# A change to a kernel

A Trainium2 kernel in Tile. Each change is traced through the code before it is run; then its result is given, and at the end why.

## The inputs

From the reference program:

~~~python
D_MODEL = 1024
BATCH = 1
SEQ = 1024
DEPTH = 2
RNN_WIDTH = 1024
RNN_BLOCKS = 16
RNN_CONV = 4
LRU_C = 8.0
NSA_HEADS = 16
NSA_KV_HEADS = 4
HEAD_DIM = 64
GQA_REP = NSA_HEADS // NSA_KV_HEADS
CMP_BLOCK = 32
CMP_STRIDE = 16
CMP_HIDDEN = 128
SLC_BLOCK = 64
SLC_TOPK = 4
WINDOW = 256
Q_CHUNK = 64
FORCE_BONUS = 1.0e4
ROPE_THETA = 500000.0
ROPE_DIM = HEAD_DIM // 4
SC_WIDTH = D_MODEL
SC_CONV = 3
D_FF = 2816
FFN_CONV = 3
EPS = 1e-6
NEG = -1e30
AB_SPLITS = (RNN_WIDTH, RNN_WIDTH, NSA_HEADS * HEAD_DIM) + (NSA_KV_HEADS * HEAD_DIM,) * 6 + (3 * NSA_HEADS,)
AB_IN = sum(AB_SPLITS)
AB_MIX = RNN_WIDTH + NSA_HEADS * HEAD_DIM
kernel_name = 'hybrid_rglru_nsa_shortconv_trunk'
~~~

The reference program's inputs, by name, type and shape:

~~~text
x: float32 [1, 1024, 1024]
c: float32 [1, 1024]
mod_w: float32 [2, 1024, 6144]
mod_b: float32 [2, 6144]
norm_mix_pre: float32 [2, 1024]
norm_mix_post: float32 [2, 1024]
norm_ffn_pre: float32 [2, 1024]
norm_ffn_post: float32 [2, 1024]
ab_w_in: float32 [1, 1024, 4656]
ab_conv_w: float32 [1, 4, 1024]
ab_conv_b: float32 [1, 1024]
lru_w_r: float32 [1, 16, 64, 64]
lru_b_r: float32 [1, 1024]
lru_w_i: float32 [1, 16, 64, 64]
lru_b_i: float32 [1, 1024]
lru_lam: float32 [1, 1024]
cmp_pe_k: float32 [1, 32, 64]
cmp_pe_v: float32 [1, 32, 64]
cmp_wk1: float32 [1, 2048, 128]
cmp_wk2: float32 [1, 128, 64]
cmp_wv1: float32 [1, 2048, 128]
cmp_wv2: float32 [1, 128, 64]
ab_w_out: float32 [1, 2048, 1024]
sc_w_in: float32 [1, 1024, 3072]
sc_conv_w: float32 [1, 3, 1024]
sc_conv_b: float32 [1, 1024]
sc_w_out: float32 [1, 1024, 1024]
ffn_w_gate: float32 [2, 1024, 2816]
ffn_w_up: float32 [2, 1024, 2816]
ffn_conv_w: float32 [2, 3, 2816]
ffn_conv_b: float32 [2, 2816]
ffn_w_down: float32 [2, 2816, 1024]
~~~

## The kernel

This version passes the check below. Parts that the changes do not touch are left out, as marked.

~~~python
import math
from contextlib import ExitStack
import itertools
import numpy as np
import concourse.bass as bass
import concourse.tile as tile
from concourse import mybir
from concourse._compat import with_exitstack
FT = mybir.dt.float32
FR = mybir.dt.float32r
BF = mybir.dt.bfloat16
AF = mybir.ActivationFunctionType
OP = mybir.AluOpType
# ... lines 14 to 16 left out
T = 1024
D = 1024
NT = 8
# ... lines 20 to 22 left out
FF = 2816
NF = FF // 128
NCMP = 64
NBLK = 16
# ... lines 27 to 29 left out
def _col_layout():
    lay, off = {}, 0
    for name, n in (("c", 8), ("mod_b0", 48), ("mod_b1", 48),
# ... lines 33 to 37 left out
                    ("ident", 128), ("wk2", 128), ("wv2", 64),
# ... lines 39 to 44 left out
def _unit_order():
    order = []
    def mod(i, *vs):
        return [("mod", i, v, k) for v in vs for k in range(8)]
    for k in range(8):
        order += [("modk", k, h) for h in range(2)]
        order += [("ab", j) for j, after in zip((24, 25, 36), (1, 2, 3)) if after == k]
    later = mod(0, 2, 4, 3)
# ... lines 53 to 55 left out
    ab += [("ab", 0), ("ab", 8)]
    for j in range(7):
        ab += [("ab", j + 1), ("lru", j), ("ab", 9 + j)]
    ab += [("lru", 7), ("ab", 30), ("ab", 31)]
    for n, u in enumerate(ab):
        order.append(u)
        if u[0] == "ab" and later and n > 0:
            order.append(later.pop(0))
    order.extend(later)
# ... lines 65 to 103 stand in the diff
    def __init__(self, ctx, tc, aps, stop_after=None, dbg=None):
        self.ctx, self.tc, self.nc = ctx, tc, tc.nc
        self.aps = aps
        self.stop_after = stop_after
        self.dbg = dbg or {}
    def pool(self, name, bufs=1, **kw):
        return self.tc.tile_pool(name=name, bufs=bufs, reuse_waits="tile", **kw)
    def col(self, name, j=0, n=1):
        o = COL[name][0] + j
        return self.colt[:, o:o + n]
    def pool_sub(self, out, a, b):
        self.nc.gpsimd.tensor_tensor(out, a, b, op=OP.subtract)
    def pool_add(self, out, a, b):
        self.nc.gpsimd.tensor_tensor(out, a, b, op=OP.add)
    def w_init(self, ns, nw):
        self.ns, self.nw = ns, nw
        self.w_next = 0
        self.w_st, self.w_hl = {}, {}
        self.w_dma_n = 0
        self.w_done = set()
        self.w_split_n = 0
        self.w_used = set()
# ... lines 126 to 130 left out
        same = [k for k in range(i) if self.w_first(k) == self.w_first(i)]
        n = self.n0 if self.w_first(i) else self.ns
        return len(same) < n or same[-n] in self.w_done
    def w_pump(self, ahead):
        upto = min(len(UNITS), self.w_next + ahead)
        while True:
            moved = False
            while self.w_dma_n < len(UNITS) and self.w_room():
# ... lines 139 to 141 left out
                else:
                    st = self.p_w.tile([128, 1024], FT, name="w_st", bufs=self.ns)
                n = 256 if UNITS[i][0] == "lru" else 1024
                self.nc.sync.dma_start(st[:, :n], self.aps["wu"][i][:, :n])
                self.w_st[i] = st
                self.w_dma_n += 1
                moved = True
            while self.w_split_n < upto and self.w_split_n < self.w_dma_n:
                i = self.w_split_n
                if _is_raw(UNITS[i]):
                    self.w_split_n += 1
                    moved = True
                    continue
# ... lines 155 to 162 stand in the diff
                    self.nc.scalar.copy(h3[:, :, :64], s3[:, :, :64])
                    self.pool_sub(h3[:, :, 64:], s3[:, :, :64], h3[:, :, :64].bitcast(FT))
                    self.w_hl[i] = h3
                    self.w_done.add(i)
                    self.w_split_n += 1
                    moved = True
                    continue
                self.nc.scalar.copy(hi, st)
                for c in (slice(0, 512), slice(512, 1024)):
                    self.pool_sub(lo[:, c], st[:, c], hi[:, c].bitcast(FT))
                self.w_hl[i] = (hi.rearrange("p (k n) -> p k n", n=128), lo.rearrange("p (k n) -> p k n", n=128))
# ... lines 174 to 178 left out
    def w_get(self, want, ahead=3):
        i = self.w_next
        assert UNITS[i] == want, (UNITS[i], want)
        self.w_pump(1)
        self.w_next += 1
        self.w_pump(ahead)
        if _is_raw(UNITS[i]):
            return i, self.w_st[i]
        assert i in self.w_hl, (i, want)
        return i, self.w_hl[i]
    def w_free(self, i, pump=0):
        if _is_raw(UNITS[i]):
            self.w_done.add(i)
            self.w_st.pop(i)
        else:
            self.w_hl.pop(i)
        self.w_used.add(i)
        if pump:
            self.w_pump(pump)
    def mod_unit(self, i, v, k):
        nc = self.nc
        ui, st = self.w_get(("mod", i, v, k))
# ... lines 201 to 206 left out
        if k == 7:
            macc = self.macc
# ... lines 209 to 216 left out
    def mods_here(self, limit=99):
        n = 0
        while n < limit and self.w_next < len(UNITS) and _is_mod(UNITS[self.w_next]):
            self.mod_unit(*UNITS[self.w_next][1:])
            n += 1
            if n % 8 == 5 and self.mod_due:
                self.mod_due.pop()()
        if self.mod_due:
            self.mod_due.pop()()
    def mod_col(self, gain, i, v):
        c = self.p_sm.tile([128, 8], FT, name="rowc", bufs=2)
        self.nc.vector.scalar_tensor_tensor(c, self.modc[:, i, v * 8:v * 8 + 8], 1.0, self.col(gain, 0, 8), op0=OP.add, op1=OP.mult)
        return c
    def row(self, out, gain, i, v):
        nc = self.nc
        c = self.mod_col(gain, i, v)
        for h in range(2):
            ps = self.ps1()
            for k in range(4):
                nc.tensor.transpose(ps[:, k * 128:(k + 1) * 128], c[:, 4 * h + k:4 * h + k + 1].to_broadcast([128, 128]), self.ident)
            nc.scalar.copy(out[:, h * 512:(h + 1) * 512], ps)
    def rstd(self, x, junk):
        nc = self.nc
        v = self.p_sm.tile([128, 1], FT, name="rs_v", bufs=8)
        nc.scalar.activation(junk, x, AF.Square, accum_out=v)
        nc.vector.tensor_scalar(v, v, 1.0 / D, EPS, op0=OP.mult, op1=OP.add)
        r = self.p_sm.tile([128, 1], FT, name="rs_r", bufs=8)
        nc.gpsimd.tensor_tensor(r, v, self.mhalf, op=OP.pow)
        return r
    def bnd1(self, tt, rowG, src, dst, x, last=False):
# ... lines 247 to 253 stand in the diff
        nc.sync.dma_start(dst[s, :], x)
# ... lines 255 to 274 stand in the diff
        for k in range(8):
            for st, mv in ((hi, self.hh), (hi, self.hl), (lo, self.hh)):
                for h in halves:
                    self.nc.tensor.matmul(ps[:m, h, :], st[:, k, :m], mv[h][:, k, :],
                                          start=(n == 0), stop=(n == 23))
                n += 1
# ... lines 281 to 295 stand in the diff
        else:
            nc.scalar.copy(y, p)
            self.y_has.add(tt)
    def split(self, hi, lo, x, eng="pool", act=True):
        if act:
            self.nc.scalar.copy(hi, x)
        else:
            self.nc.vector.tensor_copy(hi, x)
        if eng == "pool":
# ... lines 305 to 315 stand in the diff
        self.ident = self.colt[:, o:o + 128]
        self.win = self.p_c.tile([128, 384], FT, name="win")
        self.mhalf = self.p_c.tile([128, 1], FT, name="mhalf")
        nc.vector.memset(self.mhalf, -0.5)
        self.modc = self.p_c.tile([128, 2, 48], FT, name="modc")
        self.cact = self.p_c.tile([128, 8], FT, name="cact")
        self.w_init(3, 5)
        self.d_x = [self.p_d.tile([T, D], FT, name=f"d_x{i}") for i in range(3)]
        self.d_q = self.p_d.tile([NH, 2, HD, T], FT, name="d_q")
        self.d_k = self.p_d.tile([2, NG, 2, HD, T], FT, name="d_k")
# ... lines 326 to 339 stand in the diff
            for k, f in self.dbg.items():
                nc.sync.dma_start(aps[k], f(self))
    def mixer_ab_in(self, es, es_kv):
        nc, tc, aps = self.nc, self.tc, self.aps
        p_ps = es.enter_context(self.pool("psA", 4, space=PSUM))
        p_h = es.enter_context(self.pool("hA", side="right"))
        p_ac = es_kv.enter_context(self.pool("attc"))
        self.vcmp = p_ac.tile([128, NG, 2, HD], FR, name="vcmp")
        self.gates = p_ac.tile([128, NT, 48], FT, name="gates")
        self.sel = p_ac.tile([128, NG, NT, NBLK], FT, name="sel")
        self.psbig = lambda: p_ps.tile([128, 2, 512], FT, name="mm")
        self.ps1 = lambda: p_ps.tile([128, 2, 512], FT, name="mm")[:, 0, :]
        h_hi = p_h.tile([128, 8, T], FR, name="hh")
        h_lo = p_h.tile([128, 8, T], FR, name="hl")
        self.hh, self.hl = ([x[:, :, h * 512:(h + 1) * 512] for h in range(2)] for x in (h_hi, h_lo))
        flat = lambda ps: ps.rearrange("p a b -> p (a b)")
        two = ("t1", "t2")
        mkbig = lambda p, two: lambda name, dt=FT: p.tile([128, 1024], dt, name=name, bufs=2 if name in two else 1)
        with self.pool("wkA0") as p:
            xs = []
            xt = p.tile([128, 8, T], FT, name="xt")
            self.new_macc = lambda v: self.p_sm.tile([128, D], FT, name="macc", bufs=1)
            self.p_w0, self.n0 = p, 2
            for tt in range(NT):
                xs.append(p.tile([128, D], FT, name="xs", bufs=8))
                nc.sync.dma_start(xs[tt], aps["x"][tt * 128:(tt + 1) * 128, :])
# ... lines 366 to 373 left out
            A = p.tile([128, 8], FT, name="A0")
            mb = self.col("mod_b0", 0, 16)
            gain = self.col("mix_pre0", 0, 8)
            opened, ks, mas, wait = {}, [], {}, []
# ... lines 378 to 388 left out
            def mod_k(k, h, ui, w):
# ... lines 390 to 411 left out
                wait.append(k)
            def h_k(k):
                sc, sh = A[:, k:k + 1], self.modc[:, 0, k:k + 1]
                hf = p.tile([128, D], FT, name="xs", bufs=8)
# ... lines 416 to 443 left out
            while UNITS[self.w_next][0] == "modk" or len(opened) < 3:
                while len(wait) > 1:
                    h_k(wait.pop(0))
                next_unit()
            while wait:
                h_k(wait.pop(0))
# ... lines 450 to 486 left out
        def unit(want, m=128):
            ui, w = self.w_get(want)
            ps = self.psbig()
            self.proj(w, ps, m)
            self.w_free(ui)
            return ps
        def step():
            self.tick += 1
            run_due()
            self.mods_here()
# ... lines 497 to 506 left out
        for nm in ("wk2", "wv2"):
# ... lines 508 to 595 left out
        ui, _, ps = opened[GATES]
# ... lines 597 to 658 left out
            def trans():
                ps = self.psbig()
                psf = ps.rearrange("p a (b n) -> p (a b) n", n=128)
                for tt in range(NT):
                    nc.tensor.transpose(psf[:, tt, :], sT[:, tt * 128:(tt + 1) * 128], self.ident)
                sm = big("t5")
                s4 = sm.rearrange("p (t s n) -> p t s n", t=NT, s=2)
                s3 = sm.rearrange("p (a n) -> p a n", n=NCMP)
                nc.vector.tensor_tensor(s4, psf.rearrange("p t (s n) -> p t s n", s=2),
                                        cmask[:, :, None, :].to_broadcast([128, NT, 2, NCMP]), op=OP.add)
                mx = p.tile([128, 16], FT, name="cmx")
                nc.vector.tensor_reduce(mx, s3, axis=AX.X, op=OP.max)
                nc.vector.tensor_scalar(mx, mx, -1e29, None, op0=OP.max)
                nc.vector.tensor_tensor(s3, s3, mx[:, :, None].to_broadcast([128, 16, NCMP]), op=OP.subtract)
                nc.scalar.activation(sm, sm, AF.Exp)
                sr = p.tile([128, 16], FT, name="csr")
                nc.vector.tensor_reduce(sr, s3, axis=AX.X, op=OP.add)
                nc.vector.tensor_scalar(sr, sr, 1e-30, None, op0=OP.max)
                nc.vector.reciprocal(sr, sr)
                nc.vector.tensor_tensor(s3, s3, sr[:, :, None].to_broadcast([128, 16, NCMP]), op=OP.mult)
                if j % 2 == 0:
                    imps[g] = p.tile([128, NT, NCMP + 4], FT, name="imp")
                    nc.gpsimd.memset(imps[g], 0.0)
                im = imps[g][:, :, 1:1 + NCMP]
                for s in range(2):
                    nc.vector.tensor_tensor(im, im, s4[:, :, s, :], op=OP.add)
                pg = big("t6")
                g4 = gates.rearrange("p t (h b) -> p t h b", b=3)[:, :, 2 * j:2 * j + 2, 0]
                nc.gpsimd.tensor_tensor(pg.rearrange("p (t s n) -> p t s n", t=NT, s=2), s4,
                                        g4[:, :, :, None].to_broadcast([128, NT, 2, NCMP]), op=OP.mult)
                dst = self.d_pg[g, :, :, 2 * (j % 2):2 * (j % 2) + 2, :].rearrange("t p s n -> p t (s n)")
                nc.sync.dma_start(dst, pg.rearrange("p (t n) -> p t n", t=NT))
                if j % 2 == 1:
                    topk(g)
# ... lines 693 to 757 left out
        def conv(j):
            ps = unit(("ab", j))
            X = flat(ps)
            xc = big("t1")
            cw = lambda k: self.col("ab_cw", k * 8 + j)
            nc.scalar.activation(xc, X, AF.Identity, scale=cw(3), bias=self.col("ab_cb", j))
            for s in (1, 2, 3):
                nc.vector.scalar_tensor_tensor(xc[:, s:], X[:, :T - s], cw(3 - s), xc[:, s:], op0=OP.mult, op1=OP.add)
            xh, xl = big("t2", FR), big("t3", FR)
            self.split(xh, xl, xc)
            step()
            return xc, xh, xl
# ... lines 770 to 775 left out
        def rnn(j, xc, xh, xl, gg):
            ui, bd = self.w_get(("lru", j))
            bh, bl = p.tile([128, 256], FR, name="bdh", bufs=1), p.tile([128, 256], FR, name="bdl", bufs=1)
# ... lines 779 to 791 left out
            th = big("t7")
# ... lines 793 to 807 left out
        nxt = conv(0), gate(0)
        for j in range(7):
            (x, gg), x1 = nxt, conv(j + 1)
            rnn(j, *x, gg)
            nxt = x1, gate(j + 1)
# ... lines 813 to 823 left out
        self.order = [(g, qt) for g in range(NG) for qt in ((0, 4, 1, 5, 2, 6, 3, 7) if g < NG - 1 else (4,0,5,1,6,2,7,3))]
        self.first = self.unit_load(*self.order[0])
    def load_k(self, g):
        ks = []
# ... lines 828 to 840 left out
    def unit_load(self, g, qt):
# ... lines 842 to 847 left out
        return {"g": g, "qt": qt, "q": q.bitcast(FR), "pg": pg, "nk": nk}
    def attention(self, es):
        nc, tc, aps = self.nc, self.tc, self.aps
        p_s = es.enter_context(self.pool("psS", 3, space=PSUM))
        p_t = es.enter_context(self.pool("psT", 3, space=PSUM))
        p_o = es.enter_context(self.pool("psO", space=PSUM))
        p_dn = es.enter_context(self.pool("psD", space=PSUM))
        p2 = es.enter_context(self.pool("att2"))
        p = es.enter_context(self.pool("att"))
        self.junk = lambda: p2.tile([128, D], BF, name="junk")
        mk_pb = lambda: p2.tile([128, 1024], FT, name="pb", bufs=4)
        mk_ol = lambda: p2.tile([64, 4, 128], FT, name="ol", bufs=1)
        mk_of = lambda: p2.tile([128, 2, 128], FT, name="of", bufs=1)
        mk_oc = lambda: p2.tile([128, 2, 2, 128], FR, name="oc", bufs=2)
        for f in (mk_pb, self.junk, mk_ol, mk_of, mk_oc):
            f()
        p2.tile([128, 512], FT, name="dummy", bufs=1)
        self.ps1 = lambda: p_dn.tile([128, 512], FT, name="dn")
        win = self.win
        gates = self.gates.rearrange("p t (h b) -> p t h b", b=3)
# ... lines 868 to 874 stand in the diff
                nc.scalar.copy(y, ps)
                self.y_has.add((tt, h))
        def down_half(tt, h, ws, ah, al, s):
            ps = p_dn.tile([128, 512], FT, name="dn")
            n, last = 0, 3 * len(ws) - 1
            for f, (hi, lo) in enumerate(ws):
                for st, mv in ((ah, hi), (ah, lo), (al, hi)):
                    nc.tensor.matmul(ps, st[:, f, s], mv[:, 4 * h:4 * h + 4, :], start=(n == 0), stop=(n == last))
                    n += 1
            y_half(tt, h, ps)
        rn = {}
        def rn_load(c, tt):
# ... lines 887 to 889 left out
            rn[c, tt] = t.bitcast(FR)
        def filler(c, ws):
            tts = [qt for _, qt in self.order[8 * c:8 * c + 8]]
            rn_load(c, tts[0])
            for n, tt in enumerate(tts):
                if n < 7:
                    rn_load(c, tts[n + 1])
                t = rn.pop((c, tt))
                for h in range(2):
                    yield lambda h=h, t=t, tt=tt: down_half(tt, h, ws, t[:, :, 0, :], t[:, :, 1, :], slice(0, 128))
        def score_steps(st):
# ... lines 901 to 906 left out
            ks = KV[g][0]
            st["P"], st["W"] = [], []
            w0 = max(0, nk - 384)
            nw = nk - w0
            for hp in range(2):
                mx = p.tile([128, 2, 4], FT, name="mx", bufs=3)
                sm = p.tile([128, 2, 2], FT, name="sm", bufs=3)
                for hh in range(2):
                    h = 2 * hp + hh
                    P = mk_pb() if qt >= 4 else p.tile([128, 512], FT, name="ps", bufs=4)
                    W = p.tile([128, 384], FT, name="pw", bufs=8)
                    st["P"].append(P)
                    st["W"].append(W)
                    def scores(h=h, hh=hh, P=P, W=W, mx=mx, sm=sm):
                        prev = -3e38
                        for c0 in range(0, nk, 512):
# ... lines 923 to 926 left out
                            acc = mx[:, hh, c0 // 512:c0 // 512 + 1]
# ... lines 928 to 942 left out
                def norm(hp=hp, sm=sm):
                    nc.vector.reciprocal(sm, sm)
                    nc.vector.tensor_tensor(sm, sm, gates[:, qt, 4 * g + 2 * hp:4 * g + 2 * hp + 2, 1:3], op=OP.mult)
                    for hh in range(2):
                        P, W = st["P"][2 * hp + hh], st["W"][2 * hp + hh]
# ... lines 948 to 950 left out
        def pv_steps(st):
# ... lines 952 to 957 left out
            last = len(items) - 1
            def tr(n):
                kind, k = items[n]
                ps = p_t.tile([128, 4, 128], FT, name="t")
                m = 64 if kind == "c" else 128
                for h in range(4):
                    if kind == "c":
                        src = pg[:, h, :]
                    elif kind == "s":
                        src = st["P"][h][:, k * 128:(k + 1) * 128]
                    else:
                        src = st["W"][h][:, k * 128 - w0:k * 128 - w0 + 128]
# ... lines 970 to 975 left out
                else:
                    lo = p2.tile([128, 4, 128], FR, name="ptl", bufs=3)
                    nc.vector.tensor_tensor(lo, ps, hi.bitcast(FT), op=OP.subtract)
                    tiles[n] = (hi, lo)
            def pv(n):
                kind, k = items[n]
                hi, lo = tiles.pop(n)
# ... lines 983 to 1015 left out
        for _ in score_steps_run(score_steps(cur)):
            pass
        for n, (g, qt) in enumerate(units):
# ... lines 1019 to 1023 left out
            nxt = None
            sc = iter(())
            if n + 1 < len(units):
                if units[n + 1][0] != g:
                    load_k(g + 1)
                nxt = unit_load(*units[n + 1])
                sc = score_steps(nxt)
# ... lines 1031 to 1037 left out
            for _ in pvs:
# ... lines 1039 to 1044 left out
                while done_f < nf and (done_f + 1) * npv <= (k + 1) * nf:
                    f = next(fill[g], None)
# ... lines 1047 to 1049 left out
            for f in sc:
                f()
            ws = [x[1] for x in wsa[g]]
            oc = cur["oc"]
            for h in range(2):
                down_half(qt, h, ws, oc[:, 0], oc[:, 1], slice(0, 128))
            if g == NG - 1:
                if n % 8 == 0:
                    rowG = self.p_sm.tile([128, D], FT, name="macc", bufs=1)
                    self.row(rowG, "mix_post0", 0, 2)
                    bx = self.p_kv.tile([128, 2, T], FT, name="k0", bufs=2)
                if nxt:
                    self.bnd1(qt, rowG, aps["x"], self.d_x[0], bx[:, n % 2, :])
                else:
                    self.last = (qt, rowG)
            cur = nxt
        for x in wsr[NG - 1] + wsa[NG - 1]:
            self.w_free(x[0])
# ... lines 1068 to 1204 stand in the diff
        yield
@with_exitstack
def trunk_kernel(ctx, tc, aps, stop_after=None, dbg=None):
    K(ctx, tc, aps, stop_after, dbg).run()
def _cols_of(v):
    v = np.asarray(v, np.float32)
    return v.reshape(-1, 128).T
def host_arrays(inp):
    f = lambda k: np.asarray(inp[k], np.float32)
# ... lines 1214 to 1218 left out
    for i in range(2):
# ... lines 1220 to 1223 left out
        put(f"ffn_cw{i}", np.concatenate([_cols_of(f("ffn_conv_w")[i, k]) for k in range(3)], 1))
        put(f"ffn_cb{i}", _cols_of(f("ffn_conv_b")[i]))
# ... lines 1226 to 1252 left out
    lru = np.zeros((8, 128, 256), np.float32)
# ... lines 1254 to 1261 left out
    mw, fg, fu, fd = f("mod_w"), f("ffn_w_gate"), f("ffn_w_up"), f("ffn_w_down")
# ... lines 1263 to 1269 left out
        elif u[0] in srcs:
            wu[i] = ktile(srcs[u[0]], u[1])
        elif u[0] in rows:
            wu[i] = rows[u[0]][u[1] * 128:(u[1] + 1) * 128]
        elif u[0] in k1:
# ... lines 1275 to 1283 left out
            wu[i] = ktile((fg if u[0] == "fg" else fu)[u[1]], u[2])
    return {"x": np.ascontiguousarray(f("x")[0]), "cols": cols, "rope": rope, "wu": wu}
def kernel(**inputs):
# ... lines 1287 to 1290 left out
    arrays, aps = {}, {}
    for name, a in host_arrays(inputs).items():
        arrays[f"in_{name}_dram"] = a
        aps[name] = nc.dram_tensor(f"in_{name}_dram", a.shape, mybir.dt.from_np(a.dtype), kind="ExternalInput").ap()
    aps["out"] = nc.dram_tensor("out_0_dram", (T, D), FT, kind="ExternalOutput").ap()
# ... lines 1296 to 1299 left out
~~~

## The check

Each version is built for the chip and then run in the instruction-level simulator with its race detector on. The run must end, and the outputs must be finite and agree with the reference within bounds. A version can fail by a data race, a semaphore race, a deadlock, NaN or inf, wrong values, a read of memory that it has not written, or a refusal by the build. The simulator fills memory that was never written with NaN and refuses most reads of bytes that still belong to an earlier tile. Tile gives a tile its slot at its first write; tiles of one tag take their slots in the order in which the code first writes them, while other ready work may be reordered; a deadlock over slots is found when the kernel is built.

## Change 1, to the kernel above

~~~diff
--- before.py
+++ after.py
@@ -65,39 +65,31 @@
     for g in range(4):
         order += [("abo", 2 * g), ("abo", 2 * g + 1), ("abo", 8 + 2 * g), ("abo", 9 + 2 * g)]
     def ffn(i, mods):
-        for c in range(NF // 2 + 1):
-            if c < NF // 2:
-                for f in (2 * c, 2 * c + 1):
-                    order.extend([("fg", i, f), ("fu", i, f)])
-                    if mods:
-                        order.append(mods.pop(0))
-            if c == NF // 2:
-                order.extend(mods)
-                order.extend(("fd", i, f) for f in range(NF - 4, NF))
-            elif 0 < c < NF // 2 - 1:
-                order.extend([("fd", i, 2 * c - 2), ("fd", i, 2 * c - 1)])
-                if mods:
-                    order.append(mods.pop(0))
+        for f in range(NF):
+            order.extend([("fg", i, f), ("fu", i, f)])
+            if mods and f > 0:
+                order.append(mods.pop(0))
+        for f in range(NF):
+            order.append(("fd", i, f))
+            if mods:
+                order.append(mods.pop(0))
     ffn(0, mod(0, 5) + mod(1, 1, 0))
     mods = mod(1, 2, 4, 3)
-    for c in range(5):
-        if c < 4:
-            for j in (2 * c, 2 * c + 1):
-                for k in (1, 2, 0):
-                    order.append(("sc", 8 * k + j))
-                    if mods:
-                        order.append(mods.pop(0))
-        if c in (1, 2):
-            order.extend([("sco", 2 * c - 2), ("sco", 2 * c - 1)])
-        if c == 4:
-            order.extend(("sco", j) for j in range(4, 8))
+    for c in range(4):
+        for us in ((8 + 2 * c, 16 + 2 * c), (9 + 2 * c, 17 + 2 * c), (2 * c, 2 * c + 1)):
+            order.extend(("sc", u) for u in us)
+            if c + us[0] > 8:
+                order.extend(mods.pop(0) for _ in range(2))
+    order.extend(("sco", j) for j in range(4))
+    order.extend(mods)
+    order.extend(("sco", j) for j in range(4, 8))
     ffn(1, mod(1, 5))
     return order
 UNITS = _unit_order()
 GATES = ("ab", 36)
 N_FIRST = 19
 def _is_raw(u):
-    return u[0] in ("mod", "modk", "lru")
+    return u[0] in ("mod", "modk", "lru", "fg", "fu", "fd", "sc", "sco")
 def _is_mod(u):
     return u[0] == "mod"
 class K:
@@ -155,8 +147,8 @@
                 prev = [k for k in range(i) if not _is_raw(UNITS[k])]
                 if len(prev) >= self.nw and prev[-self.nw] not in self.w_used:
                     break
-                hi = self.p_w.tile([128, 1024], FR, name="w_hi", bufs=self.nw)
-                lo = self.p_w.tile([128, 1024], FR, name="w_lo", bufs=self.nw)
+                hi = self.p_wx.tile([128, 1024], FR, name="w_hi", bufs=self.nw)
+                lo = self.p_wx.tile([128, 1024], FR, name="w_lo", bufs=self.nw)
                 st = self.w_st.pop(i)
                 if UNITS[i] == GATES:
                     h3, s3 = (x.rearrange("p (k n) -> p k n", n=128) for x in (hi, st))
@@ -247,7 +239,7 @@
         nc = self.nc
         s = slice(tt * 128, (tt + 1) * 128)
         nc.sync.dma_start(x, src[s, :])
-        y = self.y[:, tt, :]
+        y = self.y[tt]
         r = self.rstd(y, self.junk())
         nc.vector.tensor_tensor(y, y, rowG, op=OP.mult)
         nc.vector.scalar_tensor_tensor(x, y, r, x, op0=OP.mult, op1=OP.add)
@@ -255,20 +247,6 @@
         if not last:
             r = self.rstd(x, self.junk())
             nc.scalar.activation(y, x, AF.Copy, scale=r)
-    def to_h(self, src, half, A, B, tmp, ks=range(8)):
-        nc = self.nc
-        for k in ks:
-            ps = self.ps1()
-            for q in range(4):
-                nc.tensor.transpose(ps[:, q * 128:(q + 1) * 128], src(4 * half + q)[:, k * 128:(k + 1) * 128], self.ident)
-            hf = tmp()
-            nc.vector.tensor_scalar(hf, ps, A[:, k:k + 1], B[:, k:k + 1], op0=OP.mult, op1=OP.add)
-            hh, hl = self.hh[half][:, k, :], self.hl[half][:, k, :]
-            nc.scalar.copy(hh, hf)
-            if k % 2:
-                self.pool_sub(hl, hf, hh.bitcast(FT))
-            else:
-                nc.vector.tensor_tensor(hl, hf, hh.bitcast(FT), op=OP.subtract)
     def proj(self, w, ps, m=128, halves=(0, 1)):
         hi, lo = w
         n = 0
@@ -281,15 +259,14 @@
     def down(self, tt, ws, acts, ps):
         n, last = 0, 3 * len(ws) - 1
         s = slice(tt * 128, (tt + 1) * 128)
-        for (ah, al), (hi, lo) in zip(acts, ws):
-            for st, mv in ((ah, hi), (ah, lo), (al, hi)):
+        for a, w in zip(acts, ws):
+            for st, mv in ((0, 0), (0, 1), (1, 0)):
                 for h in range(2):
-                    self.nc.tensor.matmul(ps[:, h, :], st[:, s], mv[:, 4 * h:4 * h + 4, :],
-                                          start=(n == 0), stop=(n == last))
+                    self.nc.tensor.matmul(ps[:, h, :], a[:, st, s], w[h][mv], start=(n == 0), stop=(n == last))
                 n += 1
     def y_add(self, tt, ps):
         nc = self.nc
-        y = self.y[:, tt, :]
+        y = self.y[tt]
         p = ps.rearrange("p a b -> p (a b)")
         if tt in self.y_has:
             nc.vector.tensor_tensor(y, p, y, op=OP.add)
@@ -305,11 +282,15 @@
             self.pool_sub(lo, x, hi.bitcast(FT))
         else:
             self.nc.vector.tensor_tensor(lo, x, hi.bitcast(FT), op=OP.subtract)
+    def y_tile(self, n, name="y"):
+        return self.p_y.tile([128, 1024], FT, name=name, tag=f"y{n}")
     def run(self):
         nc, tc, ctx, aps = self.nc, self.tc, self.ctx, self.aps
         self.p_c = ctx.enter_context(tc.tile_pool(name="const", bufs=1))
         self.p_sm = ctx.enter_context(tc.tile_pool(name="small", bufs=2))
         self.p_w = ctx.enter_context(tc.tile_pool(name="w", bufs=4))
+        es_wx = ExitStack()
+        self.p_wx = es_wx.enter_context(self.pool("wx"))
         self.p_d = ctx.enter_context(tc.tile_pool(name="dram", bufs=1, space=DRAM))
         self.colt = self.p_c.tile([128, N_SMALL], FT, name="colt")
         o = COL["ident"][0]
@@ -326,14 +307,16 @@
         self.d_v = self.p_d.tile([2, NG, 128, NT * 2 * HD], FT, name="d_v")
         self.d_pg = self.p_d.tile([NG, NT, 128, 4, NCMP], FT, name="d_pg")
         self.d_rn = self.p_d.tile([8, 128, 2, T], FT, name="d_rn")
+        self.d_act = [self.p_d.tile([n, 128, T], FT, name=f"d_act{i}") for i, n in enumerate((NF, 8, NF))]
         es_h, es_kv = ExitStack(), ExitStack()
         self.mixer_ab_in(es_h, es_kv)
         es_h.close()
-        p_y = ctx.enter_context(self.pool("y", side="right"))
-        self.y = p_y.tile([128, NT, D], FT, name="y")
+        self.p_y = ctx.enter_context(self.pool("y", side="right"))
+        self.y = [self.y_tile(tt) for tt in range(NT)]
         with ExitStack() as es:
             self.attention(es)
         es_kv.close()
+        es_wx.close()
         with ExitStack() as es:
             self.rest(es)
         if self.dbg:
@@ -868,7 +851,7 @@
         self.y_has = set()
         KV, load_k, load_v, unit_load = self.KV, self.load_k, self.load_v, self.unit_load
         def y_half(tt, h, ps):
-            y = self.y[:, tt, h * 512:(h + 1) * 512]
+            y = self.y[tt][:, h * 512:(h + 1) * 512]
             if (tt, h) in self.y_has:
                 nc.vector.tensor_tensor(y, ps, y, op=OP.add)
             else:
@@ -1068,137 +1051,297 @@
     def rest(self, es):
         nc, tc, aps = self.nc, self.tc, self.aps
         p_ps = es.enter_context(self.pool("psF", 4, space=PSUM))
-        p0, ph1, p1, ph0, p = (es.enter_context(self.pool(n)) for n in ("wkF0", "hF1", "wkF1", "hF0", "wkF"))
+        p_x = es.enter_context(self.pool("px"))
+        p_h = es.enter_context(self.pool("hF"))
+        p_j = es.enter_context(self.pool("junkF"))
         self.psbig = lambda: p_ps.tile([128, 2, 512], FT, name="mm")
         self.ps1 = lambda: p_ps.tile([128, 2, 512], FT, name="mm")[:, 0, :]
-        mk = lambda p, nm: p.tile([128, 8, 512], FR, name=nm)
-        self.hh, self.hl = ([mk(ph0, nm), mk(ph1, nm)] for nm in ("hh", "hl"))
-        flat = lambda ps: ps.rearrange("p a b -> p (a b)")
-        mk_acc = lambda: p0.tile([128, 1024], FT, name="acc", bufs=2)
-        m_n = itertools.count()
-        mk_m = lambda n=None: (p0, p1)[(next(m_n) if n is None else n) % 2].tile([128, 1024], FT, name="m")
-        self.junk = lambda: p0.tile([128, D], BF, name="junk")
-        atile = lambda: (p.tile([128, 2, T], FR, name="ah", bufs=2), p.tile([128, 2, T], FR, name="al", bufs=2))
-        def bnd2(i, gain, v_sc, v_sh, half, tmp, ks=range(8)):
-            A, B = self.mod_col(gain, i, v_sc), self.modc[:, i, v_sh * 8:v_sh * 8 + 8]
-            self.to_h(lambda tt: self.y[:, tt, :], half, A, B, tmp, ks)
-        def chunk(kind, acts):
-            us = [self.w_get(u) for u in kind]
+        self.junk = lambda: p_j.tile([128, D], BF, name="junk")
+        half = lambda h: slice(512 * h, 512 * h + 512)
+        def w_tile(ph, n, name):
+            return self.y_tile((n + (4 if ph == 0 else 0)) % 8, name)
+        def slot(n, name, dt=FR):
+            return p_h.tile([128, 2, 1024], dt, name=name, tag=f"s{n}")
+        wt = {}
+        def wsplit(src):
+            hi, lo = p_x.tile([128, 512], FR, name="xh", bufs=10), p_x.tile([128, 512], FR, name="xl", bufs=10)
+            nc.scalar.copy(hi, src)
+            self.pool_sub(lo, src, hi.bitcast(FT))
+            return hi, lo
+        def pair_jobs(ph, u1, u2):
             self.mods_here()
-            for tt in range(NT):
+            i1, s1 = self.w_get(u1)
+            a11, a12 = s1[:, half(0)], s1[:, half(1)]
+            wt[u1, "A11"] = wsplit(a11)
+            yield
+            wt[u1, "A12"] = wsplit(a12)
+            yield
+            i2, s2 = self.w_get(u2)
+            a21, a22 = s2[:, half(0)], s2[:, half(1)]
+            S12, S34 = w_tile(ph, 0, "S12"), w_tile(ph, 1, "S34")
+            S1, S2, S3, S4 = S12[:, half(0)], S12[:, half(1)], S34[:, half(0)], S34[:, half(1)]
+            tt = nc.vector.tensor_tensor
+            tt(S1, a21, a22, op=OP.add)
+            tt(S2, S1, a11, op=OP.subtract)
+            wt[u1, "S2"] = wsplit(S2)
+            tt(S4, a12, S2, op=OP.subtract)
+            tt(S3, a11, a21, op=OP.subtract)
+            self.w_free(i1, 2)
+            yield
+            wt[u1, "S1"] = wsplit(S1)
+            yield
+            wt[u1, "S3"] = wsplit(S3)
+            yield
+            wt[u1, "S4"] = wsplit(S4)
+            yield
+            wt[u1, "A22"] = wsplit(a22)
+            self.w_free(i2, 2)
+            yield
+        def out_jobs(u):
+            self.mods_here()
+            i, s = self.w_get(u)
+            wt[u, 0] = wsplit(s[:, half(0)])
+            yield
+            wt[u, 1] = wsplit(s[:, half(1)])
+            self.w_free(i, 2)
+            yield
+        def phases():
+            fg = lambda i: [(("fg", i, f), ("fu", i, f)) for f in range(NF)]
+            sc = [p for c in range(4) for p in ((8 + 2 * c, 16 + 2 * c), (9 + 2 * c, 17 + 2 * c), (2 * c, 2 * c + 1))]
+            return [fg(0), [("fd", 0, f) for f in range(NF)], [(("sc", a), ("sc", b)) for a, b in sc],
+                    [("sco", j) for j in range(8)], fg(1), [("fd", 1, f) for f in range(NF)]]
+        def all_jobs():
+            for n, us in enumerate(phases()):
+                for u in us:
+                    for _ in (out_jobs(u) if n % 2 else pair_jobs(n, *u)):
+                        yield n
+        jobs = all_jobs()
+        done = [0, 0]
+        def jobs_upto(n):
+            while done[0] < n and next(jobs, None) is not None:
+                done[0] += 1
+        def job_count(n):
+            return sum((2 if m % 2 else 7) * len(us) for m, us in enumerate(phases()[:n]))
+        BLK = {b: 2 * n for n, b in enumerate(("B11", "B21", "B22", "T1", "T2", "T3", "T4"))}
+        hb = {}
+        def new_blocks(names):
+            for b in names:
+                t = [slot(BLK[b] + e, b).rearrange("p a (b n) -> p (a b) n", n=512) for e in range(2)]
+                hb[b] = t
+        def bsplit(b, k, x, dve=False):
+            hi, lo = hb[b][0][:, k, :], hb[b][1][:, k, :]
+            nc.scalar.copy(hi, x)
+            if dve:
+                nc.vector.tensor_tensor(lo, x, hi.bitcast(FT), op=OP.subtract)
+            else:
+                self.pool_sub(lo, x, hi.bitcast(FT))
+        def trans(ps, th, k):
+            for q in range(4):
+                nc.tensor.transpose(ps[:, q * 128:(q + 1) * 128], self.y[4 * th + q][:, k * 128:(k + 1) * 128], self.ident)
+        def affine(out, ps, AB, k):
+            nc.vector.tensor_scalar(out, ps, AB[0][:, k:k + 1], AB[1][:, k:k + 1], op0=OP.mult, op1=OP.add)
+        def h_first(th, AB, tmp, ks=range(8)):
+            for k in ks:
+                if k % 4 == 0:
+                    new_blocks(("B11", "B21")[k // 4:k // 4 + 1])
+                ps = self.ps1()
+                trans(ps, th, k)
+                hf = tmp[k % 4]
+                affine(hf, ps, AB, k)
+                bsplit(("B11", "B21")[k // 4], k % 4, hf, k % 2 == 0)
+        def h_second(ph, th, AB):
+            new_blocks(("B22", "T1", "T2", "T3", "T4"))
+            sub, add = (lambda o, a, b: nc.vector.tensor_tensor(o, a, b, op=OP.subtract)), (lambda o, a, b: nc.vector.tensor_tensor(o, a, b, op=OP.add))
+            for k in range(4):
                 ps = self.psbig()
-                self.down(tt, [u[1] for u in us], acts, ps)
-                self.y_add(tt, ps)
-            for u in us:
-                self.w_free(u[0])
-        pre = {}
-        def pre_half(wants, half):
-            for u in wants:
-                self.mods_here()
-                ui, w = self.w_get(u, 1)
-                ps = self.psbig()
-                self.proj(w, ps, halves=(half,))
-                pre[u] = (ui, w, ps, 1 - half)
-        def unit(want):
-            if want in pre:
-                ui, w, ps, half = pre.pop(want)
-                self.proj(w, ps, halves=(half,))
-            else:
-                ui, w = self.w_get(want)
-                ps = self.psbig()
-                self.proj(w, ps)
-            self.w_free(ui)
-            return ps
-        def last_chunk(kind, acts, i, gain, v, src, dst, nxt, wants=()):
-            us = [self.w_get(u) for u in kind]
-            rowG = self.p_sm.tile([128, D], FT, name="macc", bufs=1)
-            self.row(rowG, gain, i, v)
-            xs = [mk_acc(), mk_acc()]
-            tmp = mk_tmp(mk_m(1), mk_m(0))
-            for tt in range(NT):
-                ps = self.psbig()
-                self.down(tt, [u[1] for u in us], acts, ps)
-                self.y_add(tt, ps)
-                self.bnd1(tt, rowG, src, dst, xs[tt % 2], nxt is None)
-                if nxt and tt > 4:
-                    bnd2(*nxt, 0, tmp, (range(0), range(0, 3), range(3, 8))[tt - 5])
-            for u in us:
-                self.w_free(u[0])
-            if nxt:
-                pre_half(wants, 0)
-                bnd2(*nxt, 1, tmp)
-        def gate_up(i, f):
-            return unit(("fg", i, f)), unit(("fu", i, f))
-        def gate_post(i, f, psg, psu, ah, al):
-            X = flat(psg)
-            acc = mk_acc()
-            cw = lambda k: self.col(f"ffn_cw{i}", k * NF + f)
-            nc.scalar.activation(acc, X, AF.Identity, scale=cw(2), bias=self.col(f"ffn_cb{i}", f))
+                trans(ps[:, 0, :], th, k)
+                trans(ps[:, 1, :], th, k + 4)
+                X, Z = (w_tile(ph, n + 2 * (k % 2), "hx") for n in range(2))
+                x12, x22, z3, z = X[:, half(0)], X[:, half(1)], Z[:, half(0)], Z[:, half(1)]
+                h = lambda b, e: hb[b][e][:, k, :].bitcast(FT)
+                affine(x12, ps[:, 0, :], AB, k)
+                affine(x22, ps[:, 1, :], AB, k + 4)
+                bsplit("B22", k, x22)
+                sub(z3, x22, x12)
+                sub(x12, x12, h("B11", 0))
+                sub(x12, x12, h("B11", 1))
+                bsplit("T1", k, x12)
+                sub(z, x22, x12)
+                bsplit("T2", k, z)
+                bsplit("T3", k, z3)
+                sub(x12, h("B21", 0), z)
+                add(x12, x12, h("B21", 1))
+                bsplit("T4", k, x12, True)
+        class Pair:
+            def __init__(s, ph, u, n, ts):
+                s.ph, s.u, s.n, s.ts = ph, u, n, ts
+                s.steps = iter((s.p1, s.e1, s.p2, s.e2, s.p6, s.e6, s.p5, s.e5, s.p7, s.e7, s.p3, s.e3, s.p4, lambda: None))
+                s.left = 7
+            def step(s):
+                next(s.steps)()
+                next(s.steps)()
+                s.left -= 1
+            def early(s):
+                s.p1()
+                s.p2()
+                s.steps = iter((lambda: (s.e1(), s.e2()), s.p6, s.e6, s.p5, s.e5, s.p7, s.e7, s.p3, s.e3, s.p4, lambda: None))
+                s.left = 5
+            def late(s):
+                next(s.steps)()
+            def prod(s, bank, w, b, start):
+                wh, wl = (x.rearrange("p (k n) -> p k n", n=128) for x in wt.pop((s.u[0], w)))
+                bh, bl = hb[b]
+                n = 0
+                for k in range(4):
+                    for st, mv in ((wh, bh), (wh, bl), (wl, bh)):
+                        nc.tensor.matmul(s.ps[:, bank, :], st[:, k, :], mv[:, k, :], start=start and n == 0, stop=n == 11,
+                                         skip_group_check=True)
+                        n += 1
+            def p1(s):
+                s.ps = self.psbig()
+                s.a, s.c = s.ps[:, 0, :], s.ps[:, 1, :]
+                s.prod(0, "A11", "B11", True)
+            def e1(s):
+                s.G = w_tile(s.ph, 4 + s.n % 2, "G")
+                s.G1, s.G2 = (s.G[:, half(h)] for h in s.ts)
+                nc.scalar.copy(s.G1, s.a)
+            def p2(s):
+                s.prod(1, "A12", "B21", True)
+            def e2(s):
+                nc.vector.tensor_tensor(s.G1, s.c, s.G1, op=OP.add)
+            def p6(s):
+                s.prod(0, "S2", "T2", False)
+            def e6(s):
+                nc.scalar.copy(s.G2, s.a)
+            def p5(s):
+                s.prod(1, "S1", "T1", True)
+            def e5(s):
+                s.U = w_tile(s.ph, 2 + s.n % 2, "U")[:, :512]
+                nc.scalar.copy(s.U, s.c)
+            def p7(s):
+                s.prod(0, "S3", "T3", False)
+            def e7(s):
+                nc.vector.tensor_tensor(s.U, s.a, s.U, op=OP.add)
+            def p3(s):
+                s.prod(1, "S4", "B22", False)
+            def e3(s):
+                nc.vector.tensor_tensor(s.G2, s.c, s.G2, op=OP.add)
+            def p4(s):
+                s.prod(0, "A22", "T4", False)
+        def up_phase(ph, ts, post, first, extra):
+            us = phases()[ph]
+            base = job_count(ph)
+            end = job_count(ph + 1)
+            ps = [Pair(ph, u, n, ts) for n, u in enumerate(us)]
+            jobs_upto(base + 9)
+            ps[0].early()
+            ps[1].early()
+            first()
+            ps[0].late()
+            ps[1].late()
+            at = base + 4
+            for n, p in enumerate(ps):
+                while p.left:
+                    jobs_upto(min(at + 10, end + 8))
+                    p.step()
+                    at += 1
+                    if n == len(ps) - 1:
+                        extra(7 - p.left)
+                post(n, p)
+        acts = {}
+        def act_load(d, f):
+            t = slot(f % 14, "act")
+            nc.sync.dma_start(t[:, 1, :].bitcast(FT), d[f])
+            nc.scalar.copy(t[:, 0, :], t[:, 1, :].bitcast(FT))
+            self.pool_sub(t[:, 1, :], t[:, 1, :].bitcast(FT), t[:, 0, :].bitcast(FT))
+            acts[f] = t
+        def conv(acc, G, cw, cb):
+            nc.scalar.activation(acc, G, AF.Identity, scale=cw(2), bias=cb)
             for s in (1, 2):
-                nc.vector.scalar_tensor_tensor(acc[:, s:], X[:, :T - s], cw(2 - s), acc[:, s:], op0=OP.mult, op1=OP.add)
-            nc.scalar.activation(acc, acc, AF.Silu)
-            m = mk_m()
-            nc.vector.tensor_tensor(m, acc, flat(psu), op=OP.mult)
-            self.split(ah[:, f % 2], al[:, f % 2], m)
-        def ffn(i, tail):
+                nc.vector.scalar_tensor_tensor(acc[:, s:], G[:, :T - s], cw(2 - s), acc[:, s:], op0=OP.mult, op1=OP.add)
+        def post_ffn(i, d):
+            def post(f, p):
+                acc = w_tile(2 * i * 2, 6 + f % 2, "acc")
+                conv(acc, p.G, lambda k: self.col(f"ffn_cw{i}", k * NF + f), self.col(f"ffn_cb{i}", f))
+                nc.scalar.activation(acc, acc, AF.Silu)
+                a1, a2 = (acc[:, half(h)] for h in p.ts)
+                nc.vector.tensor_tensor(a1, a1, p.a, op=OP.mult)
+                nc.vector.tensor_tensor(a2, a2, p.U, op=OP.mult)
+                nc.sync.dma_start(d[f], acc)
+            return post
+        def post_sc(d):
+            accs = {}
+            def post(n, p):
+                c, e = divmod(n, 3)
+                if e < 2:
+                    j = 2 * c + e
+                    nc.vector.tensor_tensor(p.G1, p.G1, p.a, op=OP.mult)
+                    nc.vector.tensor_tensor(p.G2, p.G2, p.U, op=OP.mult)
+                    acc = accs[j] = self.y_tile(6 + e, "acc")
+                    conv(acc, p.G, lambda k: self.col("sc_cw", k * 8 + j), self.col("sc_cb", j))
+                    return
+                a, b = accs.pop(2 * c), accs.pop(2 * c + 1)
+                b1, b2 = (b[:, half(h)] for h in p.ts)
+                nc.vector.tensor_tensor(b1, b1, p.a, op=OP.mult)
+                nc.vector.tensor_tensor(a, a, p.G, op=OP.mult)
+                nc.vector.tensor_tensor(b2, b2, p.U, op=OP.mult)
+                nc.sync.dma_start(d[2 * c], a)
+                nc.sync.dma_start(d[2 * c + 1], b)
+            return post
+        def out_phase(ph, d, norm, src, dst, nxt):
+            us = phases()[ph]
+            base = job_count(ph)
+            self.y = [None] * NT
             self.y_has = set()
-            acts = []
-            for c in range(NF // 2):
-                ah, al = atile()
-                for e in range(2):
-                    f = 2 * c + e
-                    psg, psu = gate_up(i, f)
-                    gate_post(i, f, psg, psu, ah, al)
-                    acts.append((ah[:, e], al[:, e]))
+            last = len(us) // 2 - 1
+            for c in range(last + 1):
+                fs = (2 * c, 2 * c + 1)
+                for f in range(2 * c + 6):
+                    if f < len(us) and f not in acts and f >= 2 * c:
+                        act_load(d, f)
+                jobs_upto(min(base + 4 * c + 10, base + 2 * len(us) + (2 if nxt and c == last else 0)))
+                ws = [[wt.pop((us[f], h)) for h in range(2)] for f in fs]
+                if c == last:
                     self.mods_here()
-                if 0 < c < NF // 2 - 1:
-                    chunk([("fd", i, 2 * c - 2 + e) for e in range(2)], acts[:2])
-                    acts = acts[2:]
-            last_chunk([("fd", i, f) for f in range(NF - 4, NF)], acts, *tail)
-        def mk_tmp(*tm):
-            n = itertools.count()
-            def tmp():
-                i = next(n) % (2 * len(tm))
-                return tm[i // 2][:, 512 * (i % 2):512 * (i % 2) + 512]
-            return tmp
-        tmp = mk_tmp(mk_m(1), mk_m(0))
-        bnd2(0, "ffn_pre0", 4, 3, 1, tmp, range(2))
-        self.bnd1(*self.last, aps["x"], self.d_x[0], mk_acc())
-        bnd2(0, "ffn_pre0", 4, 3, 1, tmp, range(2, 8))
-        pre_half([("fg", 0, 0), ("fu", 0, 0)], 1)
-        bnd2(0, "ffn_pre0", 4, 3, 0, tmp)
-        ffn(0, (0, "ffn_post0", 5, self.d_x[0], self.d_x[1], (1, "mix_pre1", 1, 0), [("sc", 8), ("sc", 16)]))
-        self.y_has = set()
-        acts = []
-        for c in range(4):
-            ah, al = atile()
-            for e in range(2):
-                j = 2 * c + e
-                pss = {}
-                for k in (1, 2, 0):
-                    pss[k] = unit(("sc", 8 * k + j))
-                    if k == 2:
-                        v, mv = mk_acc(), mk_m()
-                        nc.scalar.copy(v, flat(pss[2]))
-                        nc.vector.tensor_tensor(mv, flat(pss[1]), v, op=OP.mult)
-                        acc = mk_acc()
-                        cw = lambda k: self.col("sc_cw", k * 8 + j)
-                        nc.scalar.activation(acc, mv, AF.Identity, scale=cw(2), bias=self.col("sc_cb", j))
-                        for s in (1, 2):
-                            nc.vector.scalar_tensor_tensor(acc[:, s:], mv[:, :T - s], cw(2 - s), acc[:, s:], op0=OP.mult, op1=OP.add)
-                    if k == 0:
-                        m = mk_m()
-                        nc.vector.tensor_tensor(m, acc, flat(pss[0]), op=OP.mult)
-                        self.split(ah[:, e], al[:, e], m)
-                    self.mods_here(1)
-                acts.append((ah[:, e], al[:, e]))
-            if c in (1, 2):
-                chunk([("sco", 2 * c - 2 + e) for e in range(2)], acts[:2])
-                acts = acts[2:]
-        self.mods_here()
-        last_chunk([("sco", j) for j in range(4, 8)], acts, 1, "mix_post1", 2, self.d_x[1], self.d_x[2], (1, "ffn_pre1", 4, 3),
-                   [("fg", 1, 0), ("fu", 1, 0)])
-        ffn(1, (1, "ffn_post1", 5, self.d_x[2], aps["out"], None))
+                    rowG = self.p_sm.tile([128, D], FT, name="macc", bufs=1)
+                    self.row(rowG, *norm)
+                    if nxt:
+                        AB = mods_of(*nxt)
+                        tmp = [slot(10, "hf", FT).rearrange("p a (b n) -> p (a b) n", n=512)[:, k, :] for k in range(4)]
+                for tt in range(NT):
+                    if c == 0:
+                        self.y[tt] = self.y_tile(tt)
+                    ps = self.psbig()
+                    self.down(tt, ws, [acts[f] for f in fs], ps)
+                    self.y_add(tt, ps)
+                    if c == last:
+                        self.bnd1(tt, rowG, src, dst, slot(12 + tt % 2, "x", FT)[:, 0, :], nxt is None)
+                        if nxt and tt > 4:
+                            h_first(0, AB, tmp, (range(0), range(0, 3), range(3, 8))[tt - 5])
+                for f in fs:
+                    acts.pop(f)
+            return AB if nxt else None
+        def mods_of(i, gain, v_sc, v_sh):
+            return self.mod_col(gain, i, v_sc), self.modc[:, i, v_sh * 8:v_sh * 8 + 8]
+        def acts_ahead(d, n):
+            def extra(step):
+                for f in {2: (0, 1), 4: (2, 3)}.get(step, ()):
+                    if f < n - 2:
+                        act_load(d, f)
+            return extra
+        AB = mods_of(0, "ffn_pre0", 4, 3)
+        t = slot(6, "hf", FT).rearrange("p a (b n) -> p (a b) n", n=512)
+        tmp = [t[:, k, :] for k in range(4)]
+        h_first(1, AB, tmp, range(2))
+        self.bnd1(*self.last, aps["x"], self.d_x[0], slot(12, "x", FT)[:, 0, :])
+        jobs_upto(2)
+        h_first(1, AB, tmp, range(2, 8))
+        up_phase(0, (1, 0), post_ffn(0, self.d_act[0]), lambda: h_second(0, 0, AB), acts_ahead(self.d_act[0], NF))
+        AB = out_phase(1, self.d_act[0], ("ffn_post0", 0, 5), self.d_x[0], self.d_x[1], (1, "mix_pre1", 1, 0))
+        up_phase(2, (0, 1), post_sc(self.d_act[1]), lambda: h_second(2, 1, AB), acts_ahead(self.d_act[1], 8))
+        AB = out_phase(3, self.d_act[1], ("mix_post1", 1, 2), self.d_x[1], self.d_x[2], (1, "ffn_pre1", 4, 3))
+        up_phase(4, (0, 1), post_ffn(1, self.d_act[2]), lambda: h_second(4, 1, AB), acts_ahead(self.d_act[2], NF))
+        out_phase(5, self.d_act[2], ("ffn_post1", 1, 5), self.d_x[2], aps["out"], None)
 def score_steps_run(it):
     for f in it:
         f()
~~~

### Trace

1. Hunks in order.
 - `_unit_order`: ffn becomes fg/fu pairs, then fd; sc becomes pairs, then sco; mods are re-spaced. `_is_raw` gains fg, fu, fd, sc, sco.
 - `w_hi`/`w_lo` move to pool `wx`, closed before `rest`.
 - `self.y` becomes eight tiles, tags y0..y7. `to_h` is removed.
 - `down` takes `a[:, st, s]` and `w[h][mv]`.
 - New DRAM tiles `d_act`.
 - `rest` is rewritten: pool `px` (xh, xl, 10 buffers each), `hF` (tags s0..s13), `junkF`, PSUM `psF` (4 × 2 banks); a seven-product block multiplication (`Pair`) and separate output phases.

2. Unit order against consumption. ffn(0) has 24 mods: 21 follow f=1..21 and 3 follow fd 0..2. Each job generator begins with `self.mods_here()`, so they are taken there. For sc, `c + us[0] > 8` holds for us[0] = 9; 10, 11; 12, 13; 14, 15 and, at c=3, 6 (3+6=9). That is 8 groups of 2 = 16 of 24 mods; the other 8 stand before sco 4. No pop from an empty list. v=2, 4, 3 are complete before the last sco chunk, which uses them. Every `w_get` assertion is met.

3. Staging slots: `w_st` has 3. A pair holds i1 and i2 together, with one prefetched. `w_get(u2)` needs unit i2-3 done; that is an earlier unit, already split or freed. When `out_phase` calls `mods_here` with a next-phase i1 held, the next unit is its partner, not a mod.

4. Space. The old rest pools were h 64 KiB, acc 8, m 8, junk 2, ah/al 32 = 114; w_hi/w_lo 40; w_st 12; y 32; total 198 KiB. New: 14 × 8 KiB = 112, junk 2, px 20 × 2 KiB = 40, w_st 12, y 32 = 198 KiB. In bytes, 202752 on both sides; const and small are unchanged. `es_wx` closes after `es_kv`, which was opened later.

5. Algebra. u1 rows give A11, A12 (k 0..3, 4..7), u2 rows A21, A22. S1=A21+A22, S2=S1-A11, S3=A11-A21, S4=A12-S2. T1=B12-B11, T2=B22-T1, T3=B22-B12, T4=B21-T2.
 - `e2`: G1 = P1+P2 = C11.
 - `p6` adds onto bank 0: P1+P6, copied into G2.
 - `p5` restarts bank 1: P5, copied into U.
 - `p7`: bank 0 = P1+P6+P7; `e7` makes U = that + P5 = C22.
 - `p3`: bank 1 = P5+P3; `e3` makes G2 = C12.
 - `p4`: bank 0 = P1+P6+P7+A22·T4 = C21, the sign already turned in T4.
 So G is the first unit, and p.a with p.U the second. `post_ffn` and `post_sc` use exactly that, through `p.ts`.

6. PSUM bits. Bank 0 gets a start only in p1, bank 1 in p2 and p5. The Trainium skill's PSUM page says a matmul without `first_mm` adds where the bit is set and that a synchronised read of a partial sum is allowed. Bits of all 512 columns were set by p1/p5, and ACT or DVE reads do not change them. p5's overwrite comes after e2's read, a WAR on a tile that is tracked. Each bank holds a single group. `skip_group_check=True` covers continuation after a stop; the unprinted builder signature is not judged.

7. Do the held PSUM tiles stall `h_second`? Pairs 0 and 1 hold two of four tiles, then `h_second` takes four in turn through the other two. A strict ring would put its third tile on pair 0's. The removed code did the same: `pre_half` held two mm tiles while `bnd2` made eight more, in a passing version, and slots come from a free pool. Closed.

8. px count. `jobs_upto(base + 9)` writes 9. Early consumes A11, A12 of pairs 0 and 1, so 4; then `at = base + 4` and up to base+14 are written: 10 outstanding. Each step consumes one and adds one. After pair 0, at = base+9 = 7+2 consumed. Pair 2 starts at base+14. At the end of a phase the bound end+8 leaves at most 9 outstanding before the last product. In `out_phase`, chunk c has 4c consumed and at most base+4c+10 written: at most 10. Last chunk for 22 units: 40 consumed, 46 written. Write order A11, A12, S2, S1, S3, S4, A22 equals each pair's consumption order p1, p2, p6, p5, p7, p3, p4.

9. y tags. Phase 0 (first half is tokens 512..1023): S in y4,y5, U y6,y7, G y0,y1, acc y2,y3, hx y4..y7. `jobs_upto(2)` before the end of `h_first(1)` makes only A11, A12, which touch no y tag. S12 is made after the transposes of y4..y7 are emitted. `h_second` then reads y0..y3, and G appears only in `late`, after `first()`. Later phases mirror this: S y0,y1, hx y0..y3, G y4,y5, acc y6,y7. The two extra jobs in the last out chunk again make no S tile. The last attention tile is tt=3 (order ends 7,3), which `h_first(1)` does not read, so its delayed bnd1 is in time for `h_second`.

10. s tags. B11 0,1; B21 2,3; B22 4,5; T1 6,7; T2 8,9; T3 10,11; T4 12,13. `acts_ahead` at step 2 of the last pair loads s0,s1: B11's last read was p1 in step 1. At step 4 s2,s3: B21's was p2 in step 2. Acts 4,5 on s4,s5 come after p3. In the last chunk acts 20,21 lie on 6,7 (sco 6,7 likewise), while x takes 12,13, hf 10 and the new B11/B21 0..3, whose acts were consumed. No live tile is needed after its successor's first write.

11. New reads. `act_load` early reads d[0..3], written by posts 0..3 (or sc chunks 0, 1) earlier; DRAM tiles are tracked. Its low half is loaded, rounded into the high half, then subtracted in place on the same partitions. `new_blocks` is called at k=0 and 4, so `range(2)` then `range(2, 8)` covers all. T1 and T4 read B11/B21 at the same k, all written by `h_first`.

12. Legality. GpSimd's `pool_sub` touches SBUF only. Matmul operands hi and lo are written as FR; each output is 512 fp32, one bank. Softening on precision: hi·hi, hi·lo, lo·hi are kept for the combined blocks too, so only one level of extra cancellation arises.

13. macc has one buffer. rowG for mix_post0 is last used by the delayed bnd1, before any mod: mods begin after f=1. In out phases 1 and 3 all mod groups of eight are complete before rowG, and none follows until the next phase. rowc's two buffers hold the row's column and AB.

14. Forecast. No fault survives. The riskiest new access is the accumulation on bank 0 after its partial reads; it is closed by `start=start and n == 0` with False for p6, p7, p4 after p1 set the bits. Remaining doubt lies in unprinted helper lines and numerical bounds. The version should pass.

Verdict before the run: it passes the check (chance of passing: 85 in 100).

### Result

The version passed the check. It also gave the right result on a Trainium2 chip.

## Why change 1 passed

A near version deadlocked:

~~~text
DeadlockException: Deadlock detected!
Tile S12_11305 (needed by I-11307, InstTensorTensor from kernel.py::1082) is waiting for a slot of tag 'y0' of pool 'y' (bufs=1); all of that tag's slots are held by y_4043.
Tile S34_11306 (needed by I-11314, InstTensorTensor from kernel.py::1086) is waiting for a slot of tag 'y1' of pool 'y' (bufs=1); all of that tag's slots are held by y_4044.
Tile w_st_11315 (needed by I-11316, InstDMACopy from kernel.py::137) is waiting for a slot of tag 'w_st' (without tag= or offset=, a tile's tag is its name) of pool 'w' (bufs=3); all of that tag's slots are held by w_st_9412, w_st_9419, w_st_9426.
[cut]
~~~

From that version to this one (the hunks that bear on the fault; 5 others are left out):

~~~diff
--- before.py
+++ after.py
@@ -1059,4 +1059,6 @@
         self.junk = lambda: p_j.tile([128, D], BF, name="junk")
         half = lambda h: slice(512 * h, 512 * h + 512)
+        def w_tile(ph, n, name):
+            return self.y_tile((n + (4 if ph == 0 else 0)) % 8, name)
         def slot(n, name, dt=FR):
             return p_h.tile([128, 2, 1024], dt, name=name, tag=f"s{n}")
@@ -1077,5 +1079,5 @@
             i2, s2 = self.w_get(u2)
             a21, a22 = s2[:, half(0)], s2[:, half(1)]
-            S12, S34 = self.y_tile(0, "S12"), self.y_tile(1, "S34")
+            S12, S34 = w_tile(ph, 0, "S12"), w_tile(ph, 1, "S34")
             S1, S2, S3, S4 = S12[:, half(0)], S12[:, half(1)], S34[:, half(0)], S34[:, half(1)]
             tt = nc.vector.tensor_tensor
@@ -1155,5 +1157,5 @@
                 trans(ps[:, 0, :], th, k)
                 trans(ps[:, 1, :], th, k + 4)
-                X, Z = (self.y_tile(n + 2 * (k % 2), "hx") for n in range(2))
+                X, Z = (w_tile(ph, n + 2 * (k % 2), "hx") for n in range(2))
                 x12, x22, z3, z = X[:, half(0)], X[:, half(1)], Z[:, half(0)], Z[:, half(1)]
                 h = lambda b, e: hb[b][e][:, k, :].bitcast(FT)
@@ -1172,11 +1174,19 @@
                 bsplit("T4", k, x12, True)
         class Pair:
-            def __init__(s, u, n, ts):
-                s.u, s.n, s.ts = u, n, ts
-                s.steps = iter((s.p1, s.p2, s.p6, s.p5, s.p7, s.p3, s.p4))
+            def __init__(s, ph, u, n, ts):
+                s.ph, s.u, s.n, s.ts = ph, u, n, ts
+                s.steps = iter((s.p1, s.e1, s.p2, s.e2, s.p6, s.e6, s.p5, s.e5, s.p7, s.e7, s.p3, s.e3, s.p4, lambda: None))
                 s.left = 7
             def step(s):
                 next(s.steps)()
+                next(s.steps)()
                 s.left -= 1
+            def early(s):
+                s.p1()
+                s.p2()
+                s.steps = iter((lambda: (s.e1(), s.e2()), s.p6, s.e6, s.p5, s.e5, s.p7, s.e7, s.p3, s.e3, s.p4, lambda: None))
+                s.left = 5
+            def late(s):
+                next(s.steps)()
             def prod(s, bank, w, b, start):
                 wh, wl = (x.rearrange("p (k n) -> p k n", n=128) for x in wt.pop((s.u[0], w)))
@@ -1190,23 +1200,30 @@
             def p1(s):
                 s.ps = self.psbig()
-                s.G, s.U = self.y_tile(4 + s.n % 2, "G"), self.y_tile(2 + s.n % 2, "U")[:, :512]
-                s.G1, s.G2 = (s.G[:, half(h)] for h in s.ts)
                 s.a, s.c = s.ps[:, 0, :], s.ps[:, 1, :]
                 s.prod(0, "A11", "B11", True)
+            def e1(s):
+                s.G = w_tile(s.ph, 4 + s.n % 2, "G")
+                s.G1, s.G2 = (s.G[:, half(h)] for h in s.ts)
                 nc.scalar.copy(s.G1, s.a)
             def p2(s):
                 s.prod(1, "A12", "B21", True)
+            def e2(s):
                 nc.vector.tensor_tensor(s.G1, s.c, s.G1, op=OP.add)
             def p6(s):
                 s.prod(0, "S2", "T2", False)
+            def e6(s):
                 nc.scalar.copy(s.G2, s.a)
             def p5(s):
                 s.prod(1, "S1", "T1", True)
+            def e5(s):
+                s.U = w_tile(s.ph, 2 + s.n % 2, "U")[:, :512]
                 nc.scalar.copy(s.U, s.c)
             def p7(s):
                 s.prod(0, "S3", "T3", False)
+            def e7(s):
                 nc.vector.tensor_tensor(s.U, s.a, s.U, op=OP.add)
             def p3(s):
                 s.prod(1, "S4", "B22", False)
+            def e3(s):
                 nc.vector.tensor_tensor(s.G2, s.c, s.G2, op=OP.add)
             def p4(s):
@@ -1216,11 +1233,11 @@
             base = job_count(ph)
             end = job_count(ph + 1)
-            ps = [Pair(u, n, ts) for n, u in enumerate(us)]
+            ps = [Pair(ph, u, n, ts) for n, u in enumerate(us)]
             jobs_upto(base + 9)
-            ps[0].step()
-            ps[0].step()
-            ps[1].step()
-            ps[1].step()
+            ps[0].early()
+            ps[1].early()
             first()
+            ps[0].late()
+            ps[1].late()
             at = base + 4
             for n, p in enumerate(ps):
~~~

The tightest place is the reuse of `self.y` slots. Each `y{n}` tag has one buffer, so a scratch tile can take it only after the last read of the row tile there. In phase 0 `h_first(1, ...)` has finished with y4..y7, but `h_second` still transposes y0..y3.

The near version wrote `S12, S34 = self.y_tile(0, "S12"), self.y_tile(1, "S34")` inside jobs emitted before `first()`. The message names that pair: S12 waits for 'y0' held by y_4043, S34 for 'y1' held by y_4044. The `hx` tiles also came from y0..y3, the rows still being transposed, so the readers likely could not drain either. The w_st wait likely follows, since the operations that write the S tiles read the staging tiles, which are held until those operations run.

`w_tile` adds 4 when `ph == 0`, which puts S on y4,y5 and `hx` on y4..y7. That shift puts phase 0's G on y0,y1, and later phases keep G on y4,y5; each is still read by that phase's `h_second`. So `early` runs only the products p1 and p2, and `e1`, which creates G, waits for `late`, after `first()`. The near version created G in `p1`; that this alone would stall was not run.

The deciding rule is Tile's single-slot lifetime, shown by the message and the code.

The trace in hindsight. The forecast was right, and step 9 decided it: it maps S, `hx`, G, U and acc to tags for each phase and places G after `first()`.

One sentence of step 10 is false: "No live tile is needed after its successor's first write." In `out_phase` the list `tmp` calls `slot(10, "hf", FT)` four times, which makes four tiles on the single-buffer tag s10. `h_first` writes the first of them at k=0 and again at k=4, while the code first writes the second at k=1. The build found no deadlock there; likely the k=4 work ran ahead of k=1's write, in the fourth PSUM slot.

Recounted: 24 mods given to ffn(0) and 24 to the sc section (ffn(1) has 8), 16 of the latter placed among the sc pairs, 198 KiB both before and after, 10 outstanding split pairs.

Step 14 ranked the bank 0 accumulation as riskiest, while the near failure lay in step 9's slots. Step 3 rested partly on left-out staging lines, step 6 on an unprinted builder option, step 7 partly on the removed code having passed. The result settles `skip_group_check`, the space and the precision of the seven-product form for the tested inputs; the chip run also gave the right result.

To carry over. When scratch tiles reuse the single-buffer tags of row tiles, list for each phase which rows are still to be read, and check that every scratch tile's first write, including ones made by look-ahead jobs, comes after the last such read.
